# A change to a kernel

A Trainium2 kernel in raw Bass. Each change is traced through the code before it is run; then its result is given, and at the end why.

## The inputs

From the reference program:

~~~python
D_MODEL = 1024
BATCH = 1
SEQ = 256
DEPTH = 2
GRID_W = 64
CTX_LEN = 256
EPS = 1e-6
F32 = jnp.float32
MLA_HEADS = 4
MLA_Q_RANK = 256
MLA_KV_RANK = 128
MLA_NOPE = 64
MLA_ROPE = 32
MLA_V = 64
MLA_QK = MLA_NOPE + MLA_ROPE
Q_BLOCK = 128
ROPE_BASE = 10000.0
HG_HEADS = 4
HG_DK = 64
HG_DV = 64
ML_HEADS = 4
ML_DK = 64
ML_DV = 64
RT_HEADS = 4
RT_DK = 64
RT_DV = 64
CHUNK = 64
N_BRANCH = 4
BRANCH_W = 256
D_FF = 4 * D_MODEL
IN_SIZES = (
    MLA_Q_RANK, MLA_KV_RANK, MLA_ROPE,
    HG_HEADS * HG_DK, HG_HEADS * HG_DV, HG_HEADS * HG_DK, HG_HEADS * HG_DK, HG_HEADS * HG_DV,
    ML_HEADS * ML_DK, ML_HEADS * ML_DK, ML_HEADS * ML_DV, ML_HEADS * ML_DV, 4 * ML_HEADS,
    RT_HEADS * RT_DK, RT_HEADS * RT_DK, RT_HEADS * RT_DV, RT_HEADS * RT_DV,
    N_BRANCH * D_MODEL,
)
IN_WIDTH = sum(IN_SIZES)
kernel_name = 'hybrid_mla_hgrn2_mlstm_retention_dit'
~~~

The reference program's inputs, by name, type and shape:

~~~text
x: float32 [1, 256, 1024]
c: float32 [1, 1024]
ctx: float32 [1, 256, 1024]
c_ctx: float32 [1024]
w_mod: float32 [2, 1024, 6144]
b_mod: float32 [2, 6144]
norm1_g: float32 [2, 1024]
norm2_g: float32 [2, 1024]
w_in: float32 [2, 1024, 7856]
mla_qa_g: float32 [2, 256]
mla_kva_g: float32 [2, 128]
w_uq: float32 [2, 256, 384]
w_ukv: float32 [2, 128, 512]
mla_qn_g: float32 [2, 96]
mla_kn_g: float32 [2, 96]
hg_lb_raw: float32 [2, 256]
hg_norm_g: float32 [2, 64]
ml_gate_b: float32 [2, 16]
ml_norm_g: float32 [2, 64]
rt_decay_logit: float32 [2, 2, 4]
rt_norm_g: float32 [2, 64]
w_branch: float32 [2, 4, 256, 1024]
w_out: float32 [2, 1024, 1024]
w_ff1: float32 [2, 1024, 4096]
w_ff2: float32 [2, 4096, 1024]
~~~

## The kernel

This version passes the check below. Parts that the changes do not touch are left out, as marked.

~~~python
from contextlib import ExitStack
import concourse.bass as bass
from concourse import mybir
ALU = mybir.AluOpType
ACT = mybir.ActivationFunctionType
F32 = mybir.dt.float32
F32R = mybir.dt.float32r
BF16 = mybir.dt.bfloat16
U16 = mybir.dt.uint16
AX_X = mybir.AxisListType.X
P = 128
D = 1024
KD = D // P
LAT = 256
INNER = 92
BEGINS = {"H": 0, "X": 65}
PADDED = {"H": 128, "X": 128}
# ... lines 18 to 35 left out
MLA, HG, ML, RT = range(4)
# ... lines 37 to 45 left out
    def up(self, event):
        self.count += 1
        self.events[event] = self.count
        return self.sem, 1
    def at(self, event):
        return self.sem, self.reached.get(event, 1)
def in_turns(columns):
    return columns.rearrange("p (two t) -> p t two", two=2)
def from_turns(columns):
    return columns.rearrange("p (t two) -> p two t", two=2)
def by_halves(columns):
    return columns.rearrange("p (two t) -> p two t", two=2)
# ... lines 58 to 74 left out
FIRST_TILES = [(name, j) for name in ("hff", "hfb") for j in range(2)]
# ... lines 76 to 104 left out
def ff_product(l, f, j=1):
    kind, _, b, *half = ff_block(l, f)
    return ("f1", l, 2 * b + j) if kind == "ff1" else ("f2", l, b, half[0])
# ... lines 108 to 141 left out
def build(nc, io, reached):
    with ExitStack() as ctx:
        def sb(name, cols, dt=F32):
            return ctx.enter_context(nc.sbuf_tensor(name, [P, cols], dt))
# ... lines 146 to 154 left out
        RS = sb("RS", 2 * T)[:, :].rearrange("p (a t) -> p a t", a=2)
        SG = sb("SG", 3 * T)[:, :].rearrange("p (a t) -> p a t", a=3)
# ... lines 157 to 172 left out
        with ExitStack() as shared:
            H, OUT, ACC, arena, X, ring, crow = [shared.enter_context(nc.sbuf_tensor(name, [P, units * T + PADDED.get(name, 0)], F32))
# ... lines 175 to 181 left out
        X = X[:, PADDED["X"]:].rearrange("p (k t) -> p k t", k=KD)
        H = H[:, PADDED["H"]:].rearrange("p (k t) -> p k t", k=KD)
        ACC = ACC[:, :].rearrange("p (k t) -> p k t", k=KD)
        OUT = OUT[:, :].rearrange("p (n j t) -> p n j t", n=2, j=2)
# ... lines 186 to 193 left out
        def tab(name, rows=P):
            a, b = TF[name]
            return tf[0:rows, a:b]
# ... lines 197 to 203 left out
        modv = modt[:, :].rearrange("p (l m s) -> p l m s", l=2, m=48)
        coefv = coef[:, :].rearrange("p (l w k s) -> p l w k s", l=2, w=2, k=KD)
# ... lines 206 to 213 left out
        def inner(l):
            return slice(0, T) if l == 0 else slice(INNER, INNER + LAT)
        HID_HI, HID_LO = [part(i, 16).rearrange("p (m t) -> p m t", m=16) for i in (20, 36)]
        H_HI, H_LO = [part(i, KD).rearrange("p (k t) -> p k t", k=KD) for i in (52, 12)]
        W_PARTS = [(part(60, 4), part(8, 4)), (part(0, 4), part(4, 4))]
        NR = unit(8, KD).rearrange("p (k t) -> p k t", k=KD)
        def ff_parts(l, f):
            if f == 2:
                a = place_of(73) + (place[ff_block(l, f)] % SLOTS) * SLOT
                return whi[0], parts[:, a:a + 2048]
            return W_PARTS[f % 2]
        def ff_freed(l, f):
            return product.at(ff_product(l, 2)) if f == 2 else s_wlo.at((l, f, 1))
        M_HI, M_LO = [[parts[:, place_of(i) - a:place_of(i) - a + KD * T].rearrange("p (k t) -> p k t", k=KD)
                       for a in (0, T // 4 - INNER)] for i in (0, 65)]
        A_HI, A_LO = [part(i, KD).rearrange("p (k t) -> p k t", k=KD) for i in (44, 52)]
        HQ_HI = part(52, 4)
        MG_W = part(12, 2)[:, 0:KD * 96].rearrange("p (k c) -> p k c", k=KD)
        XR = unit(0, KD).rearrange("p (k t) -> p k t", k=KD)
        def branch_high(n, j):
            return part(20 + BRANCH_HIGH[n][j % 2], 1).rearrange("p (k c) -> p k c", k=2)
        def branch_low(l, n, j):
            return low_of(l, ("gate", n, j))[:, 2048:2560].rearrange("p (k c) -> p k c", k=2)
        def branch_before(n, j):
            i = PARTED.index(("gate", n, j)) - 2
            before = PARTED[i]
# ... lines 240 to 245 stand in the diff
            a = place_of(73) + (place[part_key(l, part)] % SLOTS) * SLOT
            return parts[:, a:a + SLOT]
        LATE = unit(0, 4).rearrange("p (h t) -> p h t", h=HEADS)
        EARLY = unit(4, 4).rearrange("p (h t) -> p h t", h=HEADS)
        FT = unit(8, 4).rearrange("p (h t) -> p h t", h=HEADS)
        XP1 = unit(12, 4).rearrange("p (h t) -> p h t", h=HEADS)
        XP2 = unit(16, 4).rearrange("p (h t) -> p h t", h=HEADS)
# ... lines 253 to 298 left out
        product = signal("product")
# ... lines 300 to 318 left out
        s_sq = signal("squares")
        s_sum = signal("squares_summed")
        s_nrm = signal("normed")
        s_h = signal("mixer_input")
# ... lines 323 to 342 left out
        s_x = signal("residual")
        s_hl = signal("input_low")
        s_mh = signal("mixer_high")
        s_ml = signal("mixer_low")
        s_whi = signal("weights_high")
        s_wlo = signal("weights_low")
        s_f1 = signal("hidden_high")
# ... lines 350 to 357 left out
        new_last = {}
# ... lines 359 to 392 left out
        for n, key in enumerate(plan):
            slot_count[n % SLOTS] += 16 * len(sources(key))
            ready.append(slot_count[n % SLOTS])
        def weights(pe, key, cols=None):
# ... lines 397 to 400 left out
        def bank_of(name):
            return PS[banks.get(name, 0)]
        def read(eng, name):
            eng.wait_ge(*product.at(name))
            return bank_of(name)
        def freed(name, sig, event):
            new_frees[name] = (sig, event)
# ... lines 408 to 415 left out
        def _(pe):
            turn = [0]
            holder = {}
            def bank(name, fixed=None):
                b = ROTATING + fixed if fixed is not None else turn[0] % ROTATING
                turn[0] += fixed is None
                before = holder.get(b)
                if before is not None and frees:
                    sig, event = frees[before]
                    pe.wait_ge(*signals[sig].at(event))
                holder[b] = name
                new_banks[name] = b
                return PS[b]
# ... lines 429 to 435 left out
            def split(l, part):
                kind, c = part[0], 256
                if kind == "in":
                    a, b = IN_COLS[part[1]]
                    c = b - a
                return [w[:, 0:KD * c].rearrange("p (k c) -> p k c", k=KD) for w in (high_of(part), low_of(l, part))]
            def parted(key, l, part, j, x_hi, x_lo, n, first=None, m=P, fixed=None):
                w_hi, w_lo = split(l, part)
                ps = bank(key, fixed)
                c = slice(j * P, j * P + m)
                for k in range(KD):
# ... lines 447 to 450 left out
                    hi, lo = [in_turns(x[:, k, 0:n]) for x in (x_hi, x_lo)]
# ... lines 452 to 455 left out
            def value_step(l, name, j, k, ps):
                w_hi, w_lo = split(l, ("in", name))
# ... lines 458 to 460 left out
                hi, lo = in_turns(w_hi[:, k, :]), in_turns(w_lo[:, k, :])
# ... lines 462 to 477 left out
            def gate_products(l):
                new_last[("in", l, "mo")] = ("mgp", l)
                pe.wait_ge(*s_ml.at(("mg", l)))
# ... lines 481 to 537 left out
            def first_products(l):
                tiles = [(bank((name, l, j)), name, j) for name, j in FIRST_TILES]
# ... lines 540 to 542 left out
                for k in range(KD):
                    pair = k // 2 + 1 if l == 0 and k % 2 == 0 and k // 2 + 1 < FIRST else None
                    pe.wait_ge(*s_h.at(("h", l, 0, k)))
                    for ps, name, j in tiles:
                        w_hi = split(l, ("in", name))[0][:, k, j * P:(j + 1) * P]
                        if k % 4 == 0:
                            pe.wait_ge(*s_mh.at(("w", l, ("in", name), k // 4)))
                        pe.matmul(ps[:, :], w_hi, in_turns(M_HI[l][:, k, :]), start=(k == 0), stop=False)
                    for ps, name, j in tiles:
                        w_lo = split(l, ("in", name))[1][:, k, j * P:(j + 1) * P]
                        if k % 4 == 0:
                            pe.wait_ge(*s_ml.at(("w", l, ("in", name), k // 4)))
                        pe.matmul(ps[:, :], w_lo, in_turns(M_HI[l][:, k, :]), start=False, stop=False)
                    if pair:
                        first_rows(pair)
                    pe.wait_ge(*s_hl.at(("ml", l, k)))
                    for ps, name, j in tiles:
                        w_hi = split(l, ("in", name))[0][:, k, j * P:(j + 1) * P]
                        last = pe.matmul(ps[:, :], w_hi, in_turns(M_LO[l][:, k, :]), start=False, stop=(k == KD - 1))
                        if k == KD - 1:
                            last.then_inc(*product.up((name, l, j)))
# ... lines 564 to 569 stand in the diff
                    ps = bank(("ss", l, w, 0), fixed=0)
                    pe.wait_ge(*s_sum.at(("sum", l, w, "all")))
                    pe.matmul(ps[:, 0:n], tab("ones"), ACC[:, 0, 0:n], start=True, stop=True)\
                        .then_inc(*product.up(("ss", l, w, 0)))
                    return
                sums = [(s, slice(s * LAT, (s + 1) * LAT), bank(("ss", l, w, s), fixed=None if s else 0))
                        for s in range(n // LAT)]
                pe.wait_ge(*s_sum.at(("sum", l, w, KD - 2)))
                for s, a, ps in sums:
                    pe.matmul(ps[:, 0:LAT], tab("ones"), ACC[:, 0, a], start=True, stop=False)
                for s, a, ps in sums:
                    pe.wait_ge(*s_sq.at(("sq", l, w, KD - 1, s)))
                    pe.matmul(ps[:, 0:LAT], tab("ones"), ACC[:, KD - 1, a], start=False, stop=True)\
                        .then_inc(*product.up(("ss", l, w, s)))
                busy(("norm", l, w), 5)
            def spread(key, columns, nt, m=P):
# ... lines 586 to 590 left out
            def gate(l, n, m):
                j, i = divmod(m, 2)
                weights(pe, ("gate", l, n, j))
                parted(("gt", l, n, m), l, ("gate", n, j), i, M_HI[l], M_LO[l], T if l == 0 else LAT,
                       fixed=m % 2 if n in (HG, ML) else None)
# ... lines 596 to 612 left out
            def branch_parted(l, n, j, i, nt):
                w_hi, w_lo = branch_high(n, j), branch_low(l, n, j)
# ... lines 615 to 618 left out
                if i == 0:
                    pe.wait_ge(*s_ml.at(("branch", l, n, j)))
                for k in range(2):
                    if i + j == 0:
                        pe.wait_ge(*s_ml.at(("out", l, n, k)))
                    hi, lo = [in_turns(x[:, k, 0:nt]) for x in (x_hi, x_lo)]
# ... lines 625 to 641 left out
            def hgrn_self(l):
# ... lines 643 to 646 left out
                for h in range(HEADS):
                    for n in range(2):
                        for c, ps in chunks:
# ... lines 650 to 655 left out
                            elif h == HEADS - 1:
                                last.then_inc(*product.up(("hl", l, 0, c)))
# ... lines 658 to 980 left out
            def ff_multiply(l, f):
# ... lines 982 to 984 left out
                w_hi, w_lo = [w.rearrange("p (k c) -> p k c", k=kt) for w in ff_parts(l, f)]
                x_hi, x_lo = (H_HI, H_LO) if kind == "ff1" else (HID_HI, HID_LO)
                for j in range(width // P):
# ... lines 988 to 990 left out
                    for k in range(kt):
                        if j == 0 and k % (kt // 2) == 0:
                            pe.wait_ge(*s_wlo.at((l, f, k // (kt // 2))))
                        if f % (2 * KD) == KD:
                            pe.wait_ge(*s_f2.at(("hid", l, 16 * half[0] + k)))
                        hi, lo = [in_turns(x[:, k, inner(l)]) for x in (x_hi, x_lo)]
# ... lines 997 to 1000 left out
            def ff_first(l):
                nt = T if l == 0 else LAT
                tiles = [(f, j, bank(ff_product(l, f, j))) for f in range(2) for j in range(2)]
                for k in range(KD):
                    pe.wait_ge(*s_h.at(("h", l, 1, k)))
                    for f, j, ps in tiles:
                        w_hi, w_lo = [w.rearrange("p (k c) -> p k c", k=KD)[:, k, j * P:(j + 1) * P] for w in ff_parts(l, f)]
                        if j == 0 and k % 4 == 0:
                            pe.wait_ge(*s_wlo.at((l, f, k // 4)))
                        pe.matmul(ps[:, 0:nt], w_hi, in_turns(H_HI[:, k, inner(l)]), start=(k == 0), stop=False)
                        pe.matmul(ps[:, 0:nt], w_lo, in_turns(H_HI[:, k, inner(l)]), start=False, stop=False)
                    pe.wait_ge(*s_hl.at(("hl", l, k)))
                    for f, j, ps in tiles:
                        w_hi = ff_parts(l, f)[0].rearrange("p (k c) -> p k c", k=KD)[:, k, j * P:(j + 1) * P]
                        last = pe.matmul(ps[:, 0:nt], w_hi, in_turns(H_LO[:, k, inner(l)]), start=False, stop=(k == KD - 1))
                        if k == KD - 1:
                            last.then_inc(*product.up(ff_product(l, f, j)))
# ... lines 1018 to 1020 left out
            for l in range(DEPTH):
# ... lines 1022 to 1070 left out
                for t, (before, after) in enumerate(RT_FILL[l]):
# ... lines 1072 to 1074 left out
                    mla_weights(l, t)
                    merge(l, RT, after)
                    if not after:
                        gate(l, MLA, 1)
                    if t + 1 < nt // P:
                        mla_scores(l, t + 1)
                    else:
                        mla_spread(l)
# ... lines 1083 to 1095 stand in the diff
        @block.sync
        def _(sp):
            def load(n):
                key = plan[n]
                if n >= SLOTS and blocks_last:
                    last = blocks_last[plan[n - SLOTS]]
                    before = plan[n - SLOTS]
                    user = s_wlo if before[0] in ("ff1", "ff2") and last[0] in range(DEPTH) else product
# ... lines 1104 to 1111 left out
            for i in range(2):
                sp.dma_start(X[:, 4 * i:4 * i + 4], io["x"][:, 4 * i:4 * i + 4]).then_inc(s_input[i].sem, 16)
# ... lines 1114 to 1137 left out
            for n in range(3, len(plan)):
                load(n)
                if plan[n] == ("in", 0, "mo"):
                    sp.wait_ge(*s_hl.at(("ml", 0, KD - 1)))
# ... lines 1142 to 1151 left out
                if plan[n] == ff_block(0, 2):
                    sp.wait_ge(*product.at(("wo", 0, KD - 1)))
                    sp.dma_start(crow, io["c_rows"]).then_inc(s_crow.sem, 16)
                if plan[n] == ("in", 1, "hq"):
                    for i, ks in enumerate((slice(0, 6), slice(6, KD))):
                        sp.wait_ge(*s_x.at(("x", 0, 1, ks.stop - 1)))
                        sp.dma_start(io["spill"][:, ks], X[:, ks, 0:LAT]).then_inc(s_spill[i].sem, 16)
                if plan[n][0] == "gate" and plan[n][2:] == (RT, 2):
# ... lines 1160 to 1164 left out
                    sp.dma_start(XR[:, :, 0:LAT] if l else XR, io["spill"] if l else io["x"]).then_inc(s_xr.sem, 16)
# ... lines 1166 to 1172 left out
            for ks in (slice(0, 4), slice(4, 7), slice(7, KD)):
                sp.wait_ge(*s_x.at(("x", DEPTH - 1, 1, ks.stop - 1)))
                sp.dma_start(io["out"][:, ks], X[:, ks, 0:LAT]).then_inc(s_out.sem, 16)
            sp.wait_ge(s_out.sem, 3 * 16)
        @block.scalar
        def _(act):
            def square(l, w, k):
                n = T if (w == 0 or l == 0) else LAT
                if l == 0 and w == 0 and k % 4 == 0:
                    act.wait_ge(s_input[k // 4].sem, 16)
                if l > 0 or w > 0:
                    x = (l if w else l - 1, 0 if w else 1, k)
                    if k == KD - 1:
                        for s in range(n // LAT):
                            a = slice(s * LAT, (s + 1) * LAT)
                            act.wait_ge(*s_x.at(("x", *x) if (s + 1) * LAT == n else ("first", *x)))
                            act.activation(ACC[:, k, a], X[:, k, a], ACT.Square, scale=D ** -0.5)\
                                .then_inc(*s_sq.up(("sq", l, w, k, s)))
                        return
# ... lines 1192 to 1198 stand in the diff
                if w == 0 and l:
                    part_high(l, ("in", "hff"))
                    part_high(l, ("in", "hfb"))
                for k in range(KD) if w or l == 0 else [KD - 1]:
                    if w == 1 and k in (0, 2, 4):
                        part_high(l, ("out", 1 + k // 2))
                    square(l, w, k)
                    if w == 1 and k in (4, 6):
                        split_high(l, k // 2 - 2)
                if l == 0 and w == 0:
                    act.preload_act_table_set("natural_log_exp_and_others")
                    act.wait_ge(s_tab.sem, 16)
                for s in range(1 if l == 0 and w == 0 else n // LAT):
                    ps = read(act, ("ss", l, w, s))
                    freed(("ss", l, w, s), "squares", ("ln", l, w, s))
                    a = slice(0, n) if l == 0 and w == 0 else slice(s * LAT, (s + 1) * LAT)
                    r = RS[:, 0, a]
                    act.activation(r, ps[:, 0:a.stop - a.start], ACT.Ln, bias=tab("eps")).then_inc(*s_sq.up(("ln", l, w, s)))
                    act.wait_ge(*s_sq.at(("ln", l, w, s)))
                    act.activation(r, r, ACT.Exp, scale=-0.5).then_inc(*s_sq.up(("rt", l, w, s)))
# ... lines 1219 to 1222 left out
                high, raw = (H_HI, NR) if w else (M_HI[l], ACC)
                for k in range(KD):
                    for s in range(n // LAT):
                        if k == 0 and s + 1 < n // LAT:
                            act.wait_ge(*s_nrm.at(("first", l, w)))
                        else:
                            act.wait_ge(*s_nrm.at(("n", l, w, k)))
# ... lines 1230 to 1232 left out
                    last.then_inc(*s_h.up(("h", l, w, k)))
# ... lines 1234 to 1259 left out
            def part_high(l, part):
                before = before_part(l, part) if part in PARTED else None
                if before:
                    act.wait_ge(*product.at(before))
                if (l, part) == (1, PARTED[1]):
                    act.wait_ge(*s_dot.at(("mod",) + DOTS[-1]))
                raw = weights(act, part_key(l, part))
                hi = high_of(part)
                a, b = IN_COLS[part[1]] if part[0] == "in" else (0, 256)
                h = KD * (b - a) // 2
                for x in range(2):
                    act.activation(hi[:, h * x:h * (x + 1)], raw[:, h * x:h * (x + 1)], ACT.Copy)\
                        .then_inc(*s_mh.up(("w", l, part, x)))
                if part[0] == "gate" and part[1] in OUT_HIGH:
                    n, j = part[1:]
                    if branch_before(n, j):
                        act.wait_ge(*product.at(("br", l, branch_before(n, j)[0], 2 * branch_before(n, j)[1] + 1)))
                    act.activation(branch_high(n, j), raw[:, 2048:2560].rearrange("p (k c) -> p k c", k=2), ACT.Copy)\
                        .then_inc(*s_mh.up(("branch", l, n, j)))
# ... lines 1279 to 1297 left out
            def gate_rows(l):
                ps = read(act, ("mgp", l))
                freed(("mgp", l), "projected_scalar", ("mgc", l))
                act.activation(by_halves(SG[0:96, 0, :]), from_turns(ps[0:96, :]), ACT.Copy).then_inc(*s_pa.up(("mgc", l)))
# ... lines 1302 to 1305 left out
            def merged_high(l, ks):
                nt = T if l == 0 else LAT
                for k in ks:
                    act.wait_ge(*s_ma.at(("acc", l, MLA, k)))
                    act.activation(by_halves(A_HI[:, k, inner(l)]), from_turns(ACC[:, k, 0:nt]), ACT.Copy, scale=0.5).then_inc(*s_mh.up(("a", l, k)))
            def split_high(l, f):
                if f == 2:
                    act.wait_ge(*product.at(("wo", l, 5)))
                elif f > 2:
                    act.wait_ge(*product.at(ff_product(l, f - 4 if f == 4 else f - 2)))
                raw = weights(act, ff_block(l, f))
                for x in range(2):
                    a = slice(1024 * x, 1024 * (x + 1))
                    act.activation(ff_parts(l, f)[0][:, a], raw[:, a], ACT.Copy).then_inc(*s_whi.up((l, f, x)))
            def hidden(l, m):
                nt = T if l == 0 else LAT
                ps = read(act, ("f1", l, m))
                freed(("f1", l, m), "hidden_high", ("relu", l, m))
                if m >= 2:
                    act.wait_ge(*s_fp.at(("sq", l, m - 2)))
                r = RS[:, m % 2, 0:nt]
                act.activation(r, ps[:, 0:nt], ACT.Relu).then_inc(*s_f1.up(("relu", l, m)))
# ... lines 1328 to 1334 stand in the diff
                if name in ("hff", "hfb"):
                    ps = read(act, key)
                    keys, r = (EARLY, FW) if name == "hff" else (LATE, BW)
                    for i in range(2):
                        src = from_turns(ps[64 * i:64 * i + 64, :])
                        act.activation(by_halves(keys[r, 2 * j + i, :]), src, ACT.Sigmoid, scale=-1.0)
                        last = act.activation(by_halves(FT[r, 2 * j + i, :]), src, ACT.Sigmoid)
                elif name == "hq":
                    ps = read(act, key)
                    for i in range(2):
                        for queries, r in ((LATE, FW), (EARLY, BW)):
                            last = act.activation(by_halves(queries[r, 2 * j + i, 0:nt]), from_turns(ps[64 * i:64 * i + 64, 0:nt]),
# ... lines 1347 to 1385 left out
            def branch_features(n, l):
# ... lines 1387 to 1395 left out
                for j in range(2):
                    ps = read(act, ("os", n, l, j))
                    freed(("os", n, l, j), "branch_raw", ("oln", n, l, j))
                    act.activation(RS[:, j, 0:nt], ps[:, 0:nt], ACT.Ln, bias=tab("eps")).then_inc(*s_oa.up(("oln", n, l, j)))
                for j in range(2):
                    act.wait_ge(*s_oa.at(("oln", n, l, j)))
                    act.activation(RS[:, j, 0:nt], RS[:, j, 0:nt], ACT.Exp, scale=-0.5).then_inc(*s_oa.up(("ort", n, l, j)))
            def branch_tokens(l):
                rounds = range(2 if l == 0 else 1)
                act.wait_ge(*s_lp.at(("add", l, HEADS - 1)))
                for g in rounds:
                    src = LOT[:, 2 * g:2 * g + 2, :, :].rearrange("p s h f -> p (s h f)")
                    act.activation(SQ[:, g, :], src, ACT.Square).then_inc(*s_oa.up(("osq", ML, l, g)))
                act.preload_act_table(ACT.Sqrt)
                for g in rounds:
                    act.wait_ge(*s_ov.at(("sum", ML, l, g)))
                    act.activation(broot[:, g, :], bsum[:, g, :], ACT.Sqrt, bias=tab("eps"), scale=1.0 / HD)\
                        .then_inc(*s_oa.up(("ort", ML, l, g)))
            def gate(l, n, m):
# ... lines 1415 to 1421 left out
                act.activation(SG[:, i % 3, 0:nt], ps[:, 0:nt], ACT.Tanh, scale=0.5).then_inc(*s_sg.up(("sg", l, n, m)))
# ... lines 1423 to 1451 left out
            def mlstm(l):
# ... lines 1453 to 1456 left out
                act.activation(EMT[:, 0:nt // P, :], ps[:, 0:nt // 2].rearrange("p (s g) -> p s g", g=64), ACT.Exp,
                               scale=-1.0).then_inc(*s_la.up(("em", l)))
# ... lines 1459 to 1560 left out
            for l in range(DEPTH):
# ... lines 1562 to 1631 left out
                for j in range(2):
                    ps = read(act, ("rb", l, j))
                    freed(("rb", l, j), "branch_raw", ("rb", l, j))
                    act.activation(RS[:, j, 0:nt], ps[:, 0:nt], ACT.Copy).then_inc(*s_oa.up(("rb", l, j)))
# ... lines 1636 to 1641 left out
                split_high(l, 2)
                for f in range(FF_STEPS):
                    first = ff_block(l, f)[0] == "ff1"
                    if first:
                        hidden(l, 2 * ff_block(l, f)[2])
                    m = f - 3 * KD
                    if m > 0 and l + 1 < DEPTH:
                        square(l + 1, 0, m - 1)
                    if 0 < f and f + 2 < FF_STEPS:
                        split_high(l, f + 2)
                    if first:
                        hidden(l, 2 * ff_block(l, f)[2] + 1)
                    if l == 0 and f == 1:
# ... lines 1655 to 1661 stand in the diff
                        dve.wait_ge(*s_sq.at(("sq", l, w, k)))
                        dve.tensor_tensor(ACC[:, k - 1, :], ACC[:, k - 1, :], ACC[:, k, :], ALU.add)\
                            .then_inc(*s_sum.up(("sum", l, w, k)))
                        if k > 1:
                            dve.wait_ge(*s_sum.at(("sum", l, w, k)))
                            event = ("sum", l, w, "all" if k == KD - 1 else k - 1)
                            dve.tensor_tensor(ACC[:, 0, :], ACC[:, 0, :], ACC[:, k - 1, :], ALU.add).then_inc(*s_sum.up(event))
                    for i in range(2):
# ... lines 1670 to 1676 left out
                if l == 0 and w == 0:
                    dve.wait_ge(*s_sq.at(("rt", l, w, 0)))
                raw = NR if w else ACC
                for k in range(KD):
# ... lines 1681 to 1689 left out
                    for s in range(n // LAT):
                        a = slice(s * LAT, (s + 1) * LAT)
                        if k == 0 and (l or w):
                            dve.wait_ge(*s_sq.at(("rt", l, w, s)))
                        if k == 0 and s:
                            last.then_inc(*s_nrm.up(("first", l, w)))
                        last = dve.scalar_tensor_tensor(out=raw[:, k, a], in0=X[:, k, a], scalar=coefv[:, l, w, k, s:s + 1],
                                                        in1=RS[:, 0, a], op0=ALU.mult, op1=ALU.mult)
                    last.then_inc(*s_nrm.up(("n", l, w, k)))
# ... lines 1699 to 1701 left out
            def input_low(l, w, k):
                n = T if (w == 0 or l == 0) else LAT
                raw, high, low = (NR, H_HI, H_LO) if w else (ACC, M_HI[l], M_LO[l])
                dve.wait_ge(*s_h.at(("h", l, w, k)))
# ... lines 1706 to 1713 left out
                last.then_inc(*s_hl.up((("ml", "hl")[w], l, k)))
            def sum_square(l, w, k):
                n = T if (w == 0 or l == 0) else LAT
                dve.wait_ge(*s_sq.at(("sq", l, w, k)))
                if k > 1:
                    dve.wait_ge(*s_sum.at(("sum", l, w, k - 1)))
                dve.tensor_tensor(ACC[:, 0, 0:n], ACC[:, 0, 0:n], ACC[:, k, 0:n], ALU.add)\
                    .then_inc(*s_sum.up(("sum", l, w, k)))
            def part_low(l, part, halves=range(2)):
                i = place[part_key(l, part)]
                raw = ring[:, (i % SLOTS) * SLOT:(i % SLOTS + 1) * SLOT]
                hi, lo = high_of(part), low_of(l, part)
                a, b = IN_COLS[part[1]] if part[0] == "in" else (0, 256)
                h = KD * (b - a) // 2
                for x in halves:
                    c = slice(h * x, h * (x + 1))
                    dve.wait_ge(*s_mh.at(("w", l, part, x)))
                    dve.tensor_tensor(lo[:, c], raw[:, c], hi[:, c], ALU.subtract).then_inc(*s_ml.up(("w", l, part, x)))
                if part[0] == "gate" and part[1] in OUT_HIGH:
                    n, j = part[1:]
                    dve.wait_ge(*s_mh.at(("branch", l, n, j)))
                    dve.tensor_tensor(branch_low(l, n, j), raw[:, 2048:2560].rearrange("p (k c) -> p k c", k=2),
                                      branch_high(n, j), ALU.subtract).then_inc(*s_ml.up(("branch", l, n, j)))
            def out_low(n, l):
                nt = T if l == 0 else LAT
                for j in range(2):
                    dve.wait_ge(*s_mh.at(("out", l, n, j)))
                    dve.tensor_tensor(OUT_LO[n][:, j, 0:nt], OUT[:, n % 2, j, 0:nt], OUT_HI[n][:, j, 0:nt], ALU.subtract)\
                        .then_inc(*s_ml.up(("out", l, n, j)))
            def gate_low(l):
# ... lines 1744 to 1748 left out
                dve.tensor_tensor(MG_W[:, :, 32:64], rope, MG_W[:, :, 0:32], ALU.subtract).then_inc(*s_ml.up(("mg", l)))
            def merged_low(l, ks):
                nt = T if l == 0 else LAT
                for k in ks:
                    dve.wait_ge(*s_mh.at(("a", l, k)))
                    dve.scalar_tensor_tensor(out=by_halves(A_LO[:, k, inner(l)]), in0=from_turns(ACC[:, k, 0:nt]), scalar=0.5,
                                             in1=by_halves(A_HI[:, k, inner(l)]),
                                             op0=ALU.mult, op1=ALU.subtract)\
                        .then_inc(*s_ml.up(("a", l, k)))
            def split_low(l, f):
                i = place[ff_block(l, f)]
                raw = ring[:, (i % SLOTS) * SLOT:(i % SLOTS + 1) * SLOT]
                hi, lo = ff_parts(l, f)
                for x in range(2):
                    a = slice(1024 * x, 1024 * (x + 1))
                    dve.wait_ge(*s_whi.at((l, f, x)))
                    dve.tensor_tensor(lo[:, a], raw[:, a], hi[:, a], ALU.subtract).then_inc(*s_wlo.up((l, f, x)))
                new_last[ff_block(l, f)] = ff_product(l, f) if f == 2 else (l, f, 1)
            def hidden(l, m):
# ... lines 1768 to 1775 stand in the diff
                freed(("mcol", i), "modulation", ("first", i))
                m = modv[:, 0, 0:16, :].rearrange("p (x q j) s -> p q j x s", x=2, q=FIRST)[:, i]
                b = prm(0, "bmod")[:, 0:16].rearrange("p (x q j) -> p q j x", x=2, q=FIRST)[:, i]
                dve.tensor_tensor(m, ps[:, 0:8].rearrange("p (j x s) -> p j x s", j=2, x=2),
                                  b.unsqueeze(3).broadcast_to([P, 2, 2, 2]), ALU.add).then_inc(*s_mod.up(("first", i)))
                dve.wait_ge(*s_mod.at(("first", i)))
                k = slice(2 * i, 2 * i + 2)
                dve.scalar_tensor_tensor(out=coefv[:, 0, 0, k], in0=modv[:, 0, 8 + 2 * i:10 + 2 * i, :], scalar=1.0,
                                         in1=prm(0, "g1")[:, k].unsqueeze(2).broadcast_to([P, 2, 2]),
                                         op0=ALU.add, op1=ALU.mult).then_inc(*s_mod.up(("coef", 0, 0, i)))
# ... lines 1786 to 1834 left out
            def dot_sums(l, b, n):
# ... lines 1836 to 1838 left out
                dve.tensor_tensor(modv[:, l, m, 0:sides], modv[:, l, m, 0:sides],
                                  prm(l, "bmod")[:, m].unsqueeze(2).broadcast_to([P, 2 * n, sides]), ALU.add)\
                    .then_inc(*s_mod.up(("sum", l, b)))
                dve.wait_ge(*s_mod.at(("sum", l, b)))
                for w, scale in ((0, 4), (1, 16)):
                    if (l or w) and b <= scale < b + n:
                        dve.scalar_tensor_tensor(out=coefv[:, l, w, :, 0:sides],
                                                 in0=modv[:, l, 24 * w + 8:24 * w + 16, 0:sides], scalar=1.0,
                                                 in1=prm(l, ("g1", "g2")[w]).unsqueeze(2).broadcast_to([P, KD, sides]),
                                                 op0=ALU.add, op1=ALU.mult).then_inc(*s_mod.up(("coef", l, w)))
# ... lines 1849 to 1920 left out
            def scale(tile, rows, t0, t1, L):
# ... lines 1922 to 2222 left out
            def residual(l, product_key, event):
# ... lines 2224 to 2249 left out
            for l in range(DEPTH):
# ... lines 2251 to 2342 left out
                for j in range(2):
                    dve.wait_ge(*product.at(("ao", l, last_tile)))
                    dve.wait_ge(*s_oa.at(("rb", l, j)))
                    freed(("o", MLA, l, j), "branch_gated", ("og", MLA, l, j))
                    dve.tensor_tensor(OUT[:, MLA % 2, j, 0:nt], PS[ROTATING + j][:, 0:nt], RS[:, j, 0:nt], ALU.mult)\
                        .then_inc(*s_og.up(("og", MLA, l, j)))
                out_low(MLA, l)
                for m in range(KD):
                    merge(l, MLA, [m], parts=l > 0 or m > 0)
# ... lines 2352 to 2358 stand in the diff
                        dve.wait_ge(s_xr.sem, 16 * (l + 1))
                    if m == KD - 1:
                        sum_square(l, 1, m - 1)
                    residual(l, ("wo", l, m), ("x", l, 0, m))
                    if 1 < m < KD - 1:
                        sum_square(l, 1, m - 1)
                    if m == 4:
# ... lines 2366 to 2371 stand in the diff
                    kind, _, b, *half = ff_block(l, f)
                    if kind == "ff1":
                        hidden(l, 2 * b)
                    for key in extra(l, "ff", f - 1) if f else []:
                        dot(key)
                    if 0 < f and f + 2 < FF_STEPS:
                        split_low(l, f + 2)
                    if kind == "ff1":
                        hidden(l, 2 * b + 1)
                    else:
# ... lines 2382 to 2384 left out
                        if half[0]:
                            dve.wait_ge(*s_x.at(("half", l, 1, b)))
                        if half[0] and b == KD - 1 and l + 1 < DEPTH:
                            sum_square(l + 1, 0, b - 1)
# ... lines 2389 to 2392 left out
        def _(pool):
# ... lines 2394 to 2402 left out
            def hidden(l, m):
                nt = T if l == 0 else LAT
                r = RS[:, m % 2, 0:nt]
                pool.wait_ge(*s_f1.at(("relu", l, m)))
                if m >= 3:
                    pool.wait_ge(*s_f2.at(("hid", l, m - 3)))
                pool.tensor_tensor(SG[:, m % 3, 0:nt], r, r, ALU.mult).then_inc(*s_fp.up(("sq", l, m)))
# ... lines 2410 to 2422 left out
            def add(l, h):
# ... lines 2424 to 2426 left out
                pool.tensor_tensor(o, o, LTMP[:, h % 2, 0:n * HD].rearrange("p (s f) -> p s f", f=HD), ALU.add)\
                    .then_inc(*s_lp.up(("add", l, h)))
            def retention_decay(l, h):
# ... lines 2430 to 2434 left out
                pool.tensor_tensor(RD[h], RD[h], RDB, ALU.add).then_inc(*s_rp.up(("d", l, h)))
# ... lines 2436 to 2500 left out
def kernel(x, c, ctx, c_ctx, w_mod, b_mod, norm1_g, norm2_g, w_in, mla_qa_g, mla_kva_g, w_uq, w_ukv,
# ... lines 2502 to 2515 left out
    def in_order(w):
        w = np.array(w)
        for name in VALUES:
            a, b = IN_COLS[name]
            w[:, a:b] = w[:, a:b].reshape(D, P, 2).transpose(0, 2, 1).reshape(D, 256)
        return w
# ... lines 2522 to 2585 left out
~~~

## The check

Each version is built for the chip and then run in the instruction-level simulator with its race detector on. The run must end, and the outputs must be finite and agree with the reference within bounds. A version can fail by a data race, a semaphore race, a deadlock, NaN or inf, wrong values, a read of memory that it has not written, or a refusal by the build. The simulator fills memory that was never written with NaN and refuses most reads of bytes that still belong to an earlier tile.

## Change 1, to the kernel above

~~~diff
--- before.py
+++ after.py
@@ -240,6 +240,14 @@
             return before[1:] if before[0] == "gate" and before[1] in OUT_HIGH else None
         OUT_HI = {n: part(20 + i, 2).rearrange("p (j t) -> p j t", j=2) for n, i in OUT_HIGH.items()}
         OUT_LO = {n: part(8 + 2 * (n % 2), 2).rearrange("p (j t) -> p j t", j=2) for n in OUT_HIGH}
+        def turned(l, m, columns):
+            if l == 0 and m < 4:
+                return columns.rearrange("p (s t two) -> p s two t", s=2, two=2)
+            return from_turns(columns)
+        def in_order(l, m, columns):
+            if l == 0 and m < 4:
+                return columns.rearrange("p (s two t) -> p s two t", s=2, two=2)
+            return by_halves(columns)
         def high_of(part):
             return HQ_HI if part == ("in", "hq") else whi[PARTED.index(part) % 2]
         def low_of(l, part):
@@ -564,6 +572,53 @@
                             new_last[("in", l, name)] = (name, l, j)
                     if pair:
                         first_columns(pair)
+            def last_output_tiles(l):
+                w_hi, w_lo = split(l, ("out", 3))
+                for s in range(2):
+                    a = slice(s * LAT, (s + 1) * LAT)
+                    for m in (KD - 2, KD - 1):
+                        key = ("wo", l, m) if s else ("wo", l, m, "first")
+                        ps = bank(key)[:, 0:LAT]
+                        c = slice((m % 2) * P, (m % 2 + 1) * P)
+                        if s and m == KD - 1:
+                            half_sum(l, 1, 0)
+                        for k in range(KD):
+                            if s == 0 and m == KD - 2 and k % 4 == 0:
+                                pe.wait_ge(*s_ml.at(("w", l, ("out", 3), k // 4)))
+                            hi, lo = [in_turns(x[:, k, a]) for x in (A_HI, A_LO)]
+                            pe.matmul(ps, w_hi[:, k, c], hi, start=(k == 0), stop=False)
+                            pe.matmul(ps, w_hi[:, k, c], lo, start=False, stop=False)
+                            last = pe.matmul(ps, w_lo[:, k, c], hi, start=False, stop=(k == KD - 1))
+                        last.then_inc(*product.up(key))
+                new_last[("out", l, 3)] = ("wo", l, KD - 1)
+            def half_sum(l, w, s):
+                ps = bank(("ss", l, w, s), fixed=s)
+                a = slice(s * LAT, (s + 1) * LAT)
+                pe.wait_ge(*s_sum.at(("sum", l, w, KD - 2, s)))
+                pe.matmul(ps[:, 0:LAT], tab("ones"), ACC[:, 0, a], start=True, stop=False)
+                pe.wait_ge(*s_sq.at(("sq", l, w, KD - 1, s)))
+                pe.matmul(ps[:, 0:LAT], tab("ones"), ACC[:, KD - 1, a], start=False, stop=True)\
+                    .then_inc(*product.up(("ss", l, w, s)))
+            def ff_first_halves(l):
+                tiles = [(f, j, bank(ff_product(l, f, j))) for f in range(2) for j in range(2)]
+                for s in range(2):
+                    a = slice(s * LAT, (s + 1) * LAT)
+                    for k in range(KD):
+                        pe.wait_ge(*s_h.at(("h", l, 1, k, s)))
+                        for f, j, ps in tiles:
+                            w_hi, w_lo = [w.rearrange("p (k c) -> p k c", k=KD)[:, k, j * P:(j + 1) * P] for w in ff_parts(l, f)]
+                            if s == 0 and j == 0 and k % 4 == 0:
+                                pe.wait_ge(*s_wlo.at((l, f, k // 4)))
+                            pe.matmul(ps[:, a], w_hi, in_turns(H_HI[:, k, a]), start=(k == 0), stop=False)
+                            pe.matmul(ps[:, a], w_lo, in_turns(H_HI[:, k, a]), start=False, stop=False)
+                        pe.wait_ge(*s_hl.at(("hl", l, k, s)))
+                        for f, j, ps in tiles:
+                            w_hi = ff_parts(l, f)[0].rearrange("p (k c) -> p k c", k=KD)[:, k, j * P:(j + 1) * P]
+                            last = pe.matmul(ps[:, a], w_hi, in_turns(H_LO[:, k, a]), start=False, stop=(k == KD - 1))
+                            if s and k == KD - 1:
+                                last.then_inc(*product.up(ff_product(l, f, j)))
+                        if s == 0 and k == 2:
+                            half_sum(l, 1, 1)
             def norm_sum(l, w):
                 n = T if (w == 0 or l == 0) else LAT
                 if l == 0 and w == 0:
@@ -1083,13 +1138,17 @@
                     mla_output(l, t)
                 gate(l, MLA, AHEAD[l] - 1)
                 merge(l, MLA, ahead=[(MLA, m) for m in range(AHEAD[l])])
-                for b in range(4):
+                for b in range(4 if l else 3):
                     for j in range(2):
                         parted(("wo", l, 2 * b + j), l, ("out", b), j, A_HI[:, :, inner(l)], A_LO[:, :, inner(l)], nt,
                                "a" if b + j == 0 else None)
                     new_last[("out", l, b)] = ("wo", l, 2 * b + 1)
-                norm_sum(l, 1)
-                ff_first(l)
+                if l == 0:
+                    last_output_tiles(l)
+                    ff_first_halves(l)
+                else:
+                    norm_sum(l, 1)
+                    ff_first(l)
                 for f in range(1, FF_STEPS):
                     if f > 1:
                         ff_multiply(l, f)
@@ -1192,7 +1251,47 @@
                     act.wait_ge(*s_x.at(("x", *x)))
                 act.activation(ACC[:, k, 0:n], X[:, k, 0:n], ACT.Square, scale=D ** -0.5)\
                     .then_inc(*s_sq.up(("sq", l, w, k)))
+            def root(l, w, s):
+                a = slice(s * LAT, (s + 1) * LAT)
+                ps = read(act, ("ss", l, w, s))
+                freed(("ss", l, w, s), "squares", ("ln", l, w, s))
+                act.activation(RS[:, 0, a], ps[:, 0:LAT], ACT.Ln, bias=tab("eps")).then_inc(*s_sq.up(("ln", l, w, s)))
+                act.wait_ge(*s_sq.at(("ln", l, w, s)))
+                act.activation(RS[:, 0, a], RS[:, 0, a], ACT.Exp, scale=-0.5).then_inc(*s_sq.up(("rt", l, w, s)))
+            def norm_halves(l):
+                def half_square(k, s):
+                    a = slice(s * LAT, (s + 1) * LAT)
+                    act.wait_ge(*s_x.at(("x" if s else "first", l, 0, k)))
+                    act.activation(ACC[:, k, a], X[:, k, a], ACT.Square, scale=D ** -0.5).then_inc(*s_sq.up(("sq", l, 1, k, s)))
+                def half_high(k, s):
+                    a = slice(s * LAT, (s + 1) * LAT)
+                    act.wait_ge(*s_nrm.at(("n", l, 1, k, s)))
+                    act.activation(H_HI[:, k, a], NR[:, k, a], ACT.Identity, bias=modv[:, l, 24 + k, s:s + 1])\
+                        .then_inc(*s_h.up(("h", l, 1, k, s)))
+                act.preload_act_table_set("natural_log_exp_and_others")
+                for k in range(KD - 2):
+                    if k in (0, 2, 4):
+                        part_high(l, ("out", 1 + k // 2))
+                    square(l, 1, k)
+                    if k in (4, 5):
+                        split_high(l, k - 4)
+                half_square(KD - 2, 0)
+                half_square(KD - 1, 0)
+                root(l, 1, 0)
+                half_square(KD - 2, 1)
+                half_high(0, 0)
+                half_high(1, 0)
+                half_square(KD - 1, 1)
+                for k in range(2, KD):
+                    half_high(k, 0)
+                    if k == 4:
+                        root(l, 1, 1)
+                for k in range(KD):
+                    half_high(k, 1)
             def norm(l, w):
+                if (l, w) == (0, 1):
+                    norm_halves(l)
+                    return
                 n = T if (w == 0 or l == 0) else LAT
                 if w or l:
                     act.preload_act_table_set("natural_log_exp_and_others")
@@ -1328,7 +1427,7 @@
                 act.wait_ge(*s_f1.at(("relu", l, m)))
                 if m == 16:
                     act.wait_ge(*product.at(("f2", l, KD - 1, 0)))
-                act.activation(by_halves(HID_HI[:, m % 16, inner(l)]), from_turns(r), ACT.Square).then_inc(*s_f1.up(("high", l, m)))
+                act.activation(in_order(l, m, HID_HI[:, m % 16, inner(l)]), turned(l, m, r), ACT.Square).then_inc(*s_f1.up(("high", l, m)))
             def evac(l, name, j):
                 nt = T if l == 0 else LAT
                 key = (name, l, j)
@@ -1655,7 +1754,55 @@
                         condition_rows()
         @block.vector
         def _(dve):
+            def half_residual(l, m, s):
+                a = slice(s * LAT, (s + 1) * LAT)
+                key = ("wo", l, m) if s else ("wo", l, m, "first")
+                ps = read(dve, key)
+                freed(key, "residual", ("x" if s else "first", l, 0, m))
+                dve.scalar_tensor_tensor(out=by_halves(X[:, m, a]), in0=from_turns(ps[:, 0:LAT]), scalar=modv[:, l, 16 + m, s:s + 1],
+                                         in1=by_halves(XR[:, m, a]), op0=ALU.mult, op1=ALU.add)\
+                    .then_inc(*s_x.up(("x" if s else "first", l, 0, m)))
+            def half_sum(l, s):
+                a = slice(s * LAT, (s + 1) * LAT)
+                k = KD - 2
+                dve.wait_ge(*s_sq.at(("sq", l, 1, k, s)))
+                dve.wait_ge(*s_sum.at(("sum", l, 1, k - 1)))
+                dve.tensor_tensor(ACC[:, 0, a], ACC[:, 0, a], ACC[:, k, a], ALU.add).then_inc(*s_sum.up(("sum", l, 1, k, s)))
+            def norm_halves(l):
+                def half_norm(k, s):
+                    a = slice(s * LAT, (s + 1) * LAT)
+                    if k == 0:
+                        dve.wait_ge(*s_sq.at(("rt", l, 1, s)))
+                    dve.scalar_tensor_tensor(out=NR[:, k, a], in0=X[:, k, a], scalar=coefv[:, l, 1, k, s:s + 1], in1=RS[:, 0, a],
+                                             op0=ALU.mult, op1=ALU.mult).then_inc(*s_nrm.up(("n", l, 1, k, s)))
+                def half_low(k, s):
+                    a = slice(s * LAT, (s + 1) * LAT)
+                    dve.wait_ge(*s_h.at(("h", l, 1, k, s)))
+                    dve.scalar_tensor_tensor(out=H_LO[:, k, a], in0=NR[:, k, a], scalar=modv[:, l, 24 + k, s:s + 1],
+                                             in1=H_HI[:, k, a], op0=ALU.add, op1=ALU.subtract)\
+                        .then_inc(*s_hl.up(("hl", l, k, s)))
+                half_residual(l, KD - 2, 0)
+                half_sum(l, 0)
+                half_residual(l, KD - 1, 0)
+                half_residual(l, KD - 2, 1)
+                half_norm(0, 0)
+                half_sum(l, 1)
+                half_norm(1, 0)
+                half_residual(l, KD - 1, 1)
+                for k in range(2, KD):
+                    half_low(k - 2, 0)
+                    half_norm(k, 0)
+                half_low(KD - 2, 0)
+                half_low(KD - 1, 0)
+                half_norm(0, 1)
+                for k in range(1, KD):
+                    half_norm(k, 1)
+                    half_low(k - 1, 1)
+                half_low(KD - 1, 1)
             def norm(l, w):
+                if (l, w) == (0, 1):
+                    norm_halves(l)
+                    return
                 n = T if (w == 0 or l == 0) else LAT
                 if l == 0 and w == 0:
                     for k in range(1, KD, 2):
@@ -1768,8 +1915,8 @@
                 nt = T if l == 0 else LAT
                 dve.wait_ge(*s_f1.at(("high", l, m)))
                 dve.wait_ge(*s_fp.at(("sq", l, m)))
-                dve.tensor_tensor(by_halves(HID_LO[:, m % 16, inner(l)]), from_turns(SG[:, m % 3, 0:nt]),
-                                  by_halves(HID_HI[:, m % 16, inner(l)]), ALU.subtract)\
+                dve.tensor_tensor(in_order(l, m, HID_LO[:, m % 16, inner(l)]), turned(l, m, SG[:, m % 3, 0:nt]),
+                                  in_order(l, m, HID_HI[:, m % 16, inner(l)]), ALU.subtract)\
                     .then_inc(*s_f2.up(("hid", l, m)))
             def first_modulation(i):
                 ps = read(dve, ("mcol", i))
@@ -2352,7 +2499,7 @@
                     if l == 0 and m == 3:
                         mixer_dot(19)
                 merged_low(l, [KD - 2, KD - 1])
-                for m in range(KD):
+                for m in range(KD if l else KD - 2):
                     if m in (0, 2, 4):
                         part_low(l, ("out", 1 + m // 2))
                     if m == 0:
@@ -2366,6 +2513,9 @@
                         split_low(l, 0)
                     if m == KD - 1:
                         split_low(l, 1)
+                if l == 0:
+                    split_low(l, 1)
+                    sum_square(l, 1, KD - 3)
                 norm(l, 1)
                 split_low(l, 2)
                 for f in range(FF_STEPS):
~~~

### Trace

1. Hunks in order.
 - Helpers `turned` and `in_order`: three-level column views for l=0, m<4.
 - PE: `last_output_tiles` (wo tiles 6 and 7 in token halves, rotating banks), `half_sum` (fixed bank s), `ff_first_halves` (four rotating banks, written per half).
 - PE main: for l=0, `parted` covers out blocks 0 to 2 only, then the two new functions.
 - ACT: `root` and `norm_halves` replace `norm` for (0,1). They touch ACC, RS, NR, H_HI, and signals squares and mixer_input.
 - ACT `hidden`: new views.
 - DVE: `half_residual`, `half_sum`, `norm_halves`.
 - DVE `hidden`: new views.
 - DVE loop: six trips for l=0, then `split_low(l, 1)` and `sum_square(l, 1, KD - 3)`.

2. Column order of the wo halves. A_HI is written with `by_halves(A_HI...)` from `from_turns(ACC...)`, so it is in token order. `in_turns(x[:, k, a])` streams a 256-token half so that PSUM column 2t+two holds token 256s+128two+t. `half_residual` reads `from_turns(ps[:, 0:LAT])` into `by_halves(X[:, m, a])`, which gives (two, t) back. XR uses the same view, and the gate is side s. The values agree.

3. Column order of the hidden tiles. `ff_first_halves` writes `ps[:, a]` per half, so column 256s+2t+two is token 256s+128two+t. The Relu copy and the pool square keep that order. `turned` reads it as (s, two, t), with steps 256, 1, 2, and `in_order` writes token order. The tiles are f=0,1 and j=0,1, which `ff_first` also pairs with two ff1 blocks, giving m=0..3 and matching `m < 4`. Both functions test l==0. Three free levels on a tensor_tensor already occur in `first_modulation` ([P, j, x, s]), and one activation operand with three levels fits the four-level layout that the Trainium skill's SBUF page gives.

4. Does the second `start=True` in one bank hurt the first half? At s=1, k=0 it clears the bank's bits, not its data, as the Trainium skill's PSUM page states. The s=0 group ended at k=7 with `stop=True`, so nothing more is added to columns 0:256. Columns 256:512 overwrite at k=0 and then add. The two groups are not open at once.

5. Banks. The wo halves take four rotating banks, then ff takes four. Every holder has a free: `freed(key, "residual", ...)` for both wo keys, and `root` frees both ss keys. The value of `ROTATING` is left out. Even with four rotating banks, the last ff tile would wait for x(7), which DVE reaches once PE has issued wo(7), so there is no cycle. Fixed banks 0 and 1 were last held by MLA outputs or gates, freed before the merges end.

6. Is there a cycle among PE, ACT and DVE?
 - PE: 6first, 7first, 6, half_sum 0, 7, ff k=0..2, half_sum 1.
 - DVE: residual(6,0), sum 0 (needs sq(6,0)), residual(7,0), residual(6,1), norm(0,0) (needs rt 0), sum 1 (needs sq(6,1)), norm(1,0), residual(7,1).
 - ACT: sq(6,0), sq(7,0), root 0, sq(6,1), high(0,0), high(1,0), sq(7,1), high 2..4, root 1.
 - half_sum 0 needs sum 0 and sq(7,0). sq(7,0) needs residual(7,0), which needs 7first, already issued. Root 0 follows, then norm(0,0), then the rest.
 - half_sum 1 comes after ff k=2, which needs high(2,0) and low(2,0). DVE gives low(2,0) in trip k=4 before norm(4,0). ACT's high(4,0) and root 1 then follow, and norm(0,1) comes last. No cycle.

7. Could the earlier split of ff block 1 hang? `split_high(l, k - 4)` at k=5 needs the ring load of ff1, and PE's last wo tile now depends on ACT going further. If that load waited for wo(0,7), this would deadlock. `load` waits for `plan[n - SLOTS]`. `SLOTS` is left out, yet sync's main loop starts at `range(3, len(plan))`, so three loads come first and at least three slots are likely. The slot's former owner is then out 2 at the latest, whose last is `("wo", l, 5)`. The product exists before any new dependence. The plan order itself is left out, so a little doubt stays.

8. Does that split overwrite anything? ff1 goes to `part(0, 4)` and `part(4, 4)`, over M_HI's base. M_HI's last readers are the gates, issued before the first wo tile. Matmuls complete in order and ACT has waited for x(5), after product wo 5. `split_low(l, 1)` waits `s_whi`. Closed.

9. H_HI and A_LO are both `part(52, KD)`. high(0,0) and high(1,0) write columns 0:256 while PE may still read A_LO in `a` = 256:512 for wo(7). `inner(0)` is slice(0, T), so the bytes differ. The s=0 reads ended before product (wo,7,first), which leads through residual(7,0), sq(7,0), ss and rt 0 to norm(0,0). The s=1 columns are written only by `half_high(k, 1)`, after a norm that follows residual(7,1), which waits for wo(7).

10. NR is `unit(8, KD)`. norm(0,0) and norm(1,0) are written before wo(7) is read out. Where units lie relative to parts is left out. HID over parts 20..51 and H_HI at 52 suggest unit u at part 20+u. NR would then be parts 28..35, clear of A_HI at 44..51. H_LO is written only after residual(7,1).

11. Sums. The loop at m=2..5 adds k=1..4, then k=5 is added, and `half_sum` adds k=6 per side, waiting ("sum",0,1,5) and the matching square. PE adds ACC[7] separately. Eight squares, each once. ACC[:, 6..7] is overwritten by ACT only after x events that follow `merged_low` on DVE's queue.

12. Same-engine reads on DVE. norm(7,0) reads X written by residual(7,0), covered by rt 0, which depends on x first(7). norm(7,1) is covered by rt 1 through sq(7,1) and x(7). `half_low` waits h, which waited n. coefv and modv[24+k] have no printed `s_mod` wait here. Their DVE writes precede the x increments that ACT waited for, and rt comes back after them, so FIFO completion orders both readers.

13. Names. `at` falls back to 1 for an unknown event, so a stale ("h",0,1,k), ("hl",0,k) or ("sq",0,1,6) would race. The printed users, `ff_first`, the old `norm` and `sum_square` for k=6, are all skipped for (0,1). `input_low` takes w, and its printed w=1 use belongs with the old norm. Lines 982 to 984 and 988 to 990 of `ff_multiply` are left out. Sync still uses ("wo",0,7), and the new code raises it. RS: hidden's Relu for m=0 follows high(7,1), hence all norms.

14. Weighing: no fault followed from any printed line. The riskiest new access is H_HI's first half written over A_LO, closed by the byte split `a` and by `half_residual(l, KD - 1, 1)` coming before any s=1 write. What remains is unseen layout, the NR placement and the ring's plan. The forecast is a pass.

Verdict before the run: it passes the check (chance of passing: 83 in 100).

### Result

The version passed the check. It also gave the right result on a Trainium2 chip.

## Why change 1 passed

A near version failed with a data race:

~~~text
PsumBankConflict: PSUM bank conflict (core 0): DVE READ(ps4) and the earlier PE WRITE(ps4) both use PSUM bank 4, partitions 0-31, and nothing orders them: the earlier instruction is PE instruction #3115 and engine DVE is only synchronized with PE instructions through #3067.
Prior Instruction I-3746 :  PE Matmult out=[dt.float32@ps4_set+256:[[512, 128], [1, 256]]] in=[dt.float32r@parts_set+26496:[[47360, 128], [1, 128], [128, 2]], dt.float32r@parts_set+44544:[[47360, 128], [1, 128]]] start_tensor_calc=False stop_tensor_calc=True tile_size=(128, 128) tile_position=(0, 0)  update:S[product]++1
[cut]
~~~

From that version to this one (the hunks that bear on the fault; 2 others are left out):

~~~diff
--- before.py
+++ after.py
@@ -586,8 +587,8 @@
                                 pe.wait_ge(*s_ml.at(("w", l, ("out", 3), k // 4)))
                             hi, lo = [in_turns(x[:, k, a]) for x in (A_HI, A_LO)]
-                            pe.matmul(ps[:, a], w_hi[:, k, c], hi, start=(k == 0), stop=False)
-                            pe.matmul(ps[:, a], w_hi[:, k, c], lo, start=False, stop=False)
-                            last = pe.matmul(ps[:, a], w_lo[:, k, c], hi, start=False, stop=(k == KD - 1))
-                        last.then_inc(*product.up(("wo", l, m) if s else ("wo", l, m, "first")))
+                            pe.matmul(ps, w_hi[:, k, c], hi, start=(k == 0), stop=False)
+                            pe.matmul(ps, w_hi[:, k, c], lo, start=False, stop=False)
+                            last = pe.matmul(ps, w_lo[:, k, c], hi, start=False, stop=(k == KD - 1))
+                        last.then_inc(*product.up(key))
                 new_last[("out", l, 3)] = ("wo", l, KD - 1)
             def half_sum(l, w, s):
~~~

The place most likely to break is the overlap that the halves are for: DVE evacuates one half of a wo tile while PE computes the other. `last_output_tiles` calls `ps = bank(key)[:, 0:LAT]` inside both loops, so the four half tiles are four keys, each with its own `bank` call. `half_residual` reads by that same key with `read(dve, key)` and calls `freed(key, ...)` for each half. Any later holder therefore waits for the read through `pe.wait_ge(*signals[sig].at(event))`.

The near version wrote `ps[:, a]`. Its `bank` call is not printed, but the message and the changed lines point to one bank per m, so the second half went to columns 256 on of the bank whose first half DVE was reading. Columns were disjoint, but the conflict is by bank: the message gives PE WRITE at `ps4_set+256`, bank 4, against a DVE READ, synchronized only through #3067 while the write is #3115. That gap of 48 fits two tiles of 24 matmuls, so the pair is likely the first-half read of m=6 against the last matmul of its second half.

The deciding rule is the PSUM skill page's, and the message agrees: two engines on one bank and quadrant collide even at disjoint columns. The passing version also gave the right result on the chip; the near version on a chip is not run.

The trace in hindsight. Step 5 decided it: it notes four rotating banks for the wo halves and that `root` and both wo keys free theirs. It checked only reuse of a bank, though. No step asked whether PE writes the second half of a tile while DVE reads the first, which is where the near version failed; step 4 looked only at the written bits. Steps 5, 7, 10, 12 and 13 rested in part on left-out lines: `ROTATING`, `SLOTS` and the plan, unit placement, modulation waits, and lines of `ff_multiply`. The pass settles, for this build, that no hang, race or wrong overlap came of them.

To carry over. When a matmul tile is split so that one half is read while PE computes the other, check that the halves sit in different PSUM banks, with a wait and a free for each; disjoint columns of one bank do not protect them.
